# A change to a kernel

A Trainium2 kernel in Tile. Each change is traced through the code before it is run; then its result is given, and at the end why.

## The inputs

From the reference program:

~~~python
D_MODEL = 1024
BATCH = 1
SEQ = 512
DEPTH = 1
N_MEM = 256
MIX_WIDTH = D_MODEL
ML_HEADS = 4
ML_WIDTH = MIX_WIDTH // 2
ML_HEAD_DIM = ML_WIDTH // ML_HEADS
ML_CHUNK = 64
ML_CONV = 4
SWA_HEAD_DIM = 64
SWA_WIDTH = MIX_WIDTH - ML_WIDTH
SWA_HEADS = SWA_WIDTH // SWA_HEAD_DIM
SWA_KV_HEADS = SWA_HEADS // 4
SWA_GROUP = SWA_HEADS // SWA_KV_HEADS
SWA_KV_WIDTH = SWA_KV_HEADS * SWA_HEAD_DIM
WINDOW = 128
BLOCK = 128
REL_BUCKETS = 32
REL_MAX_DIST = 128
XA_HEADS = 4
XA_HEAD_DIM = D_MODEL // XA_HEADS
D_FF = 256 * ((8 * D_MODEL // 3 + 255) // 256)
FFN_CONV = 3
ALPHA = (2.0 * DEPTH) ** 0.25
BETA = (8.0 * DEPTH) ** -0.25
EPS = 1e-5
IN_SPLITS = (2 * ML_WIDTH, 3 * ML_WIDTH, 4 * ML_WIDTH, 4 * ML_WIDTH + ML_HEADS, 4 * ML_WIDTH + 2 * ML_HEADS, 4 * ML_WIDTH + 2 * ML_HEADS + SWA_WIDTH, 4 * ML_WIDTH + 2 * ML_HEADS + SWA_WIDTH + SWA_KV_WIDTH)
N_IN = IN_SPLITS[-1] + SWA_KV_WIDTH
f32 = jnp.float32
D_MIX = D_MODEL
N_MIXERS = 4
GROUP_W = D_MIX // N_MIXERS
def setup_inputs(seed=0):
    out = dict(first_inputs(seed))
    for name, value in second_inputs(seed + 1).items():
        if name != "x":
            out[name + "_2"] = value
    return out
def setup_inputs(seed=0):
    import zlib
    import numpy as np
    out = dict(_drawn_inputs(seed))
    spreads = {}
    factors = {'ml_conv_b': 8.0,
     'ml_i_bias': 64.0,
     'ml_norm_g': 3.741,
     'swa_sinks': 8.0,
     'ffn_conv_b': 4.314,
     'conf_dw_b_2': 3.701,
     'conf_gn_g_2': 2.727,
     'conf_gn_b_2': 7.859,
     'lru_ba_2': 46.579,
     'lru_bx_2': 22.977,
     'lru_conv_b_2': 3.304}
    for name, (base, spread) in spreads.items():
        noise = np.random.default_rng([zlib.crc32(name.encode()), seed]).standard_normal(out[name].shape)
        drawn = base * np.exp(spread * noise) if base else spread * noise
        out[name] = __import__('jax').numpy.asarray(drawn.astype(out[name].dtype))
    for name, factor in factors.items():
        out[name] = (out[name] * factor).astype(out[name].dtype)
    return out
~~~

## The kernel

This version passes the check below. Parts that the changes do not touch are left out, as marked.

~~~python
import math
from contextlib import ExitStack
import concourse.bass as bass
import concourse.tile as tile
from concourse import mybir
from concourse._compat import with_exitstack
F32 = mybir.dt.float32
F32R = mybir.dt.float32r
AF = mybir.ActivationFunctionType
OP = mybir.AluOpType
AX = mybir.AxisListType
PSUM = bass.MemoryType.PSUM
P = 128
T = 512
NT = T // P
D = 1024
KC = D // P
D_FF = 2816
D_FF2 = 4096
N_MEM = 256
ALPHA = 2.0 ** 0.25
LN_EPS = 1e-5
RMS_EPS = 1e-6
NEG = -1.0e30
# ... lines 25 to 27 left out
def t5_bucket(n):
    if n < T5_EXACT:
        return n
    b = T5_EXACT + int(math.log(n / T5_EXACT) / math.log(T5_MAX / T5_EXACT) * (T5_BUCKETS - T5_EXACT))
    return min(b, T5_BUCKETS - 1)
@with_exitstack
def tile_two_blocks(ctx: ExitStack, tc: tile.TileContext, a: dict, out: bass.AP, dbg=None):
    nc = tc.nc
    pe, act, dve, pool, sp = nc.tensor, nc.scalar, nc.vector, nc.gpsimd, nc.sync
    def open_pool(name, side="left", space=None, bufs=1):
        kw = {"space": space} if space is not None else {"side": side}
        return tc.alloc_tile_pool(name=name, bufs=bufs, reuse_waits="tile", **kw)
    def bcast_rows(ap, n):
        return bass.AP(tensor=ap.tensor, offset=ap.offset, ap=[[0, n]] + [list(d) for d in ap.ap])
# ... lines 42 to 47 left out
    psum = open_pool("psum", space=PSUM)
    class Banks:
        def __init__(self, **roles):
            self.roles = {r: list(b) for r, b in roles.items()}
            self.held = []
        def tile(self, shape, dtype, name, tag, bufs, hold=False):
            banks = self.roles[tag]
            assert bufs == len(banks)
            b = next(b for b in banks if b not in self.held)
            banks.remove(b)
            banks.append(b)
            if hold:
                self.held.append(b)
            return psum.tile(shape, dtype, name=name, tag=f"bank{b}", bufs=1)
        def free(self, n):
            del self.held[:n]
    ident = consts.tile([P, P], F32, name="ident")
    dve.memset(ident, 1.0)
    pool.affine_select(ident, ident, pattern=[[1, P]], compare_op=OP.is_equal, fill=0.0, base=0,
                       channel_multiplier=-1)
    mhalf = consts.tile([P, 8], F32, name="mhalf")
    dve.memset(mhalf, -0.5)
    eps_t = consts.tile([P, 1], F32, name="eps_t")
    dve.memset(eps_t, LN_EPS)
    RAWB, WB = 3, 5
    def raw_tile(name):
        return rawp.tile([P, 2112], F32, name=name, tag="raw", bufs=RAWB)
    def w_tile(name):
        return wpool.tile([P, 1024], F32R, name=name, tag=name, bufs=WB)
    def load_cols(w, c0, n):
        v = raw_tile("rawc")[:, :KC * n].rearrange("p (k c) -> p k c", k=KC)
        sp.dma_start(v, w[:, c0:c0 + n].rearrange("(k p) c -> p k c", p=P))
        return v
    def load_rows(w, k0, m=2):
        v = raw_tile("rawr")[:, :m * D].rearrange("p (k c) -> p k c", k=m)
        sp.dma_start(v, w[k0 * P:(k0 + m) * P, :].rearrange("(k p) c -> p k c", p=P))
        return v
    def split(hi, lo, src):
        act.activation(hi, src, AF.Copy)
        dve.tensor_sub(lo, src, hi.bitcast(F32))
    def split_w(src, pl=None):
        shape = list(src.shape)
        n = 1
        for s in shape[1:]:
            n *= s
        if pl is None:
            hi = w_tile("wh")[:, :n]
            lo = w_tile("wl")[:, :n]
        else:
            pl, i = pl
            hi = pl.tile([P, n], F32R, name=f"wxh{i}")
            lo = pl.tile([P, n], F32R, name=f"wxl{i}")
        if len(shape) == 3:
            hi = hi.rearrange("p (k c) -> p k c", k=shape[1])
            lo = lo.rearrange("p (k c) -> p k c", k=shape[1])
        split(hi, lo, src)
        return hi, lo
    def act_set(pl, name, shift=0):
        return tuple(pl.tile([P, KC * T + 64], F32R, name=name + i, tag="a" + i)[:, shift:shift + KC * T]
                     .rearrange("p (k t) -> p k t", k=KC) for i in "hl")
    def mm3(ps, wh, wl, xh, xl, first, last):
        pe.matmul(ps, wh, xh, start=first, stop=False)
        pe.matmul(ps, wh, xl, start=False, stop=False)
        pe.matmul(ps, wl, xh, start=False, stop=last)
    def cm_mm(ps, w, A, sl):
        for k in range(KC):
            mm3(ps[:, sl] if sl is not None else ps, w[0][:, k, :], w[1][:, k, :],
                A[0][:, k, sl if sl is not None else slice(None)],
                A[1][:, k, sl if sl is not None else slice(None)], k == 0, k == KC - 1)
    FULL, LOWER, UPPER = slice(0, T), slice(0, T // 2), slice(T // 2, T)
    bg = []
    def pump(n):
        for _ in range(min(n, len(bg))):
            bg.pop(0)()
    def cm_phase(psp, tag, bufs, chunks, A, skew, between=(), rate=0):
        open_ = []
        for i, (src, evac) in enumerate(chunks):
            w = split_w(src())
            ps = psp.tile([P, T], F32, name="cm", tag=tag, bufs=bufs, hold=i < skew)
            if i < skew:
                cm_mm(ps, w, A, LOWER)
                open_.append((ps, w, evac))
                if i in AT:
                    between[AT.index(i)]()
                if i == skew - 1:
                    for ps, w, evac in open_:
                        cm_mm(ps, w, A, UPPER)
                        evac(ps)
                    psp.free(skew)
            else:
                cm_mm(ps, w, A, FULL)
                evac(ps)
                pump(rate)
    def col_blocks(w, c0, n, per=256):
        blocks = {}
        srcs = []
        for j in range(n // P):
            def get(j=j):
                b = j * P // per
                if b not in blocks:
                    blocks[b] = load_cols(w, c0 + b * per, min(per, n - b * per))
                o = j * P - b * per
                return blocks[b][:, :, o:o + P]
            srcs.append(get)
        return srcs
    def tm_cols(ws, A, tts, n, psp, tag, bufs, per_bank, evac):
        for t0 in tts[::per_bank]:
            ps = psp.tile([P, T], F32, name="tmc", tag=tag, bufs=bufs)
# ... lines 156 to 166 left out
    LATE = 4
    SK = 5
    AT = (2, 3)
    def tm_phase(psp, w, order, getA, on_tile, finish, groups, tail, before_tail, cut=None):
        ps = [[psp.tile([P, T], F32, name="tm", tag="mm", bufs=8, hold=True) for _ in range(2)] for _ in range(NT)]
        n = len(order)
        rows = {}
        def row(i):
            if i % 2 == 0:
                rows[i // 2] = load_rows(w, order[i])
            return rows[i // 2][:, i % 2, :]
        def step(t, i, wk):
            xh, xl = getA(order[i], t)
            wh, wl = wk
            for h in range(2):
                c = slice(h * T, (h + 1) * T)
                pe.matmul(ps[t][h], xh, wh[:, c], start=i == 0, stop=False)
                pe.matmul(ps[t][h], xh, wl[:, c], start=False, stop=False)
            for h in range(2):
                c = slice(h * T, (h + 1) * T)
                pe.matmul(ps[t][h], xl, wh[:, c], start=False, stop=i == n - 1)
# ... lines 188 to 216 left out
    def tm_rotate(psp, w, A, on_tile, finish, groups):
        ps = [[psp.tile([P, T], F32, name="tm", tag="mm", bufs=8, hold=True) for _ in range(2)] for _ in range(NT)]
        live = []
# ... lines 220 to 246 left out
    def to_cm(psp, tag, bufs, src, A, t, kc=KC):
        for h in range(kc // 4):
            ps = psp.tile([P, 4, P], F32, name="tr", tag=tag, bufs=bufs)
            for j in range(4):
                pe.transpose(ps[:, j, :], src[:, (h * 4 + j) * P:(h * 4 + j + 1) * P], ident)
            split(A[0][:, h * 4:h * 4 + 4, t * P:(t + 1) * P], A[1][:, h * 4:h * 4 + 4, t * P:(t + 1) * P], ps)
    def load_rows_of(srcs, raw, c0, w, queue):
        r = 0
        for s in srcs:
            queue.dma_start(raw[r:r + s.shape[0], :w], s[:, c0:c0 + w])
            r += s.shape[0]
        return r
    def load_vectors(pl, psp, tag, bufs, srcs, n, dst, queue=act, loaded=None):
# ... lines 260 to 262 left out
        for c0 in range(0, n, step):
# ... lines 264 to 269 left out
            while j < w // P:
                m = min(per, w // P - j)
                ps = psp.tile([P, T], F32, name="vps", tag=tag, bufs=bufs)
# ... lines 273 to 278 left out
    def rsqrt(pl, src, n, eps):
        t = pl.tile([P, n], F32, name="rs_e", tag="rs_e", bufs=4)
        r = pl.tile([P, n], F32, name="rs_r", tag="rs_r", bufs=4)
        dve.tensor_scalar(t, src, eps, None, op0=OP.add)
        pool.tensor_tensor(r, t, mhalf[:, :n], op=OP.pow)
        return r
    def dump(name, ap):
        if dbg is not None:
            dbg(nc, name, ap)
    w_in = a["w_in"][0]
    A0 = act_set(apool0, "x")
    psm = Banks(mm=(0, 1, 2), s=(3, 4), pt=(5, 6), o=(7,))
    warm = consts.tile([P, 1], F32, name="warm")
# ... lines 292 to 295 left out
    def grow(tag, bufs):
        return mlq.tile([P, T], F32, name="grow", tag=tag, bufs=bufs)[0:4, :]
# ... lines 298 to 300 left out
    xr = [ml.tile([P, 2080], F32, name="xraw", tag=tag)[:, :2 * D].rearrange("p (t c) -> p t c", t=2)
          for tag in ("og", "vml")]
    kvg = raw_tile("kvg").rearrange("p (k c) -> p k c", k=KC)
    def load_x(t):
        sp.dma_start(xr[t // 2][:, t % 2, :], x_in[t * P:(t + 1) * P, :])
# ... lines 306 to 315 left out
    rbT = consts.tile([8, T5_BUCKETS], F32, name="rbT")
    sp.dma_start(rbT, a["rel_bias"].rearrange("b h -> h b"))
    swo = ml.tile([P, 4, T], F32, name="swo")
    rows_t = swo.rearrange("p a b -> p (a b)")
    mlw_rows, pv_rows, vfwd = rows_t[0:5, 0:D], rows_t[0:46, D:D + 256], rows_t[0:8, 1280:1664]
    MLW = [a["ml_conv_w"][0], a["ml_conv_b"]]
    PV = [a["conf_dw_w_2"][0], a["conf_dw_b_2"], a["conf_gn_g_2"], a["conf_gn_b_2"], a["sconv_w_2"][0],
          a["lru_conv_w_2"][0], a["lru_conv_b_2"], a["lru_ba_2"], a["lru_bx_2"], a["lru_lam_2"]]
    load_rows_of(MLW, mlw_rows, 0, D, sp)
    gb = consts.tile([4, 2], F32, name="gb")
    sp.dma_start(gb[:, 0:1], a["ml_i_bias"][0].rearrange("(h o) -> h o", o=1))
    sp.dma_start(gb[:, 1:2], a["ml_f_bias"][0].rearrange("(h o) -> h o", o=1))
    nsink = consts.tile([P, 8], F32, name="nsink")
# ... lines 329 to 341 left out
    swb = sw.tile([P, 8, 256], F32, name="swb")
    pool.dma_start(swb, bass.AP(tensor=vd.tensor, offset=vd.offset, ap=[[1, P], [384, 8], [1, 256]]))
    swb = swb[:, :, ::-1]
    normg = sw.tile([P, T], F32, name="normg")
    sp.dma_start(normg, bcast_rows(a["ml_norm_g"][0], P))
    load_rows_of(PV, pv_rows, 0, 256, sp)
    swkt = [[sw.tile([P, P + T], F32R, name=f"swk{j}{i}") for i in range(2)] for j in range(2)]
    swv = [[sw.tile([P, 2, P], F32R, name=f"swv{t}{i}") for i in range(2)] for t in range(NT)]
    swk = [sw.tile([P, 2, 2, P], F32, name="swk", tag="swptl", bufs=2) for _ in range(2)]
    swk = [swk[t // 2][:, t % 2] for t in range(NT)]
    gates = [sw.tile([P, 8], F32, name=f"gates{t}") for t in range(NT)]
    def kv_evac(t, ps):
        kin = ps[:, 0:128].rearrange("p (j o d) -> p j o d", j=2, o=1).to_broadcast([P, 2, 2, 64])
        vin = ps[:, 128:256].rearrange("p (j o d) -> p j o d", j=2, o=1).to_broadcast([P, 2, 2, 64])
        dve.tensor_copy(gates[t], ps[:, 256:264])
        dve.tensor_copy(swk[t].rearrange("p j (u d) -> p j u d", u=2), kin)
        split(*[v.rearrange("p j (u d) -> p j u d", u=2) for v in swv[t]], vin)
# ... lines 359 to 362 left out
        wh, wl = [w_tile(n)[:, :(k1 - k0) * 264].rearrange("p (k c) -> p k c", k=k1 - k0) for n in ("wh", "wl")]
# ... lines 364 to 367 left out
    AHEAD = ((1,), (2, 3), (), ())
# ... lines 369 to 373 left out
    mlw = consts.tile([P, KC, 5], F32, name="mlw")
# ... lines 375 to 380 left out
    for j in range(2):
        ps = psm.tile([P, T], F32, name="ktr", tag="pt", bufs=2)
# ... lines 383 to 386 left out
    for g in range(2):
        ps = psm.tile([P, T], F32, name="gtr", tag="pt", bufs=2)
# ... lines 389 to 391 left out
    arows = ml.tile([P, 2080], F32, name="arows", tag="og")[0:4, :1280].rearrange("p (b c) -> p b c", b=10)
# ... lines 393 to 398 left out
    act.activation(ga, ga, AF.Exp, scale=-1.0)
    act.activation(ga, ga, AF.Ln, bias=1.0)
# ... lines 401 to 412 left out
    act.activation(em, em, AF.Exp, scale=-1.0)
    BL = {}
# ... lines 415 to 422 left out
    ps = psm.tile([P, 14, 4], F32, name="actr", tag="pt", bufs=2)
# ... lines 424 to 427 left out
    acol = ml.tile([P, 14, 4], F32, name="acol")
# ... lines 429 to 431 left out
    for _ in range(2):
        pair = ml.tile([P, 1280], F32R, name="swq", tag="pm", bufs=2)
        swq += [pair[:, 0:T], pair[:, T:2 * T]]
    swq += [ml.tile([P, T], F32R, name="swq", tag=tag, bufs=b) for tag, b in (("mle", 2), ("mle", 2), ("hn", 1), ("mb", 1))]
    def sq_evac(c):
        def f(ps):
            for e in range(2):
                q = swq[2 * c + e]
                r, o = slice(64 * e, 64 * e + 64), slice(64 - 64 * e, 128 - 64 * e)
                act.activation(q[r, :], ps[r, :], AF.Copy)
                dve.tensor_sub(q[o, :], ps[r, :], q[r, :].bitcast(F32))
        return f
    cm_phase(psm, "mm", 3, [(lambda c=c: sq_w[c], sq_evac(c)) for c in range(4)], A0, 0)
    def sw_group(n, j):
        kbs = [0, 1] if n else [1]
        lo = 0 if n else P
        pts = {}
        Ps = []
        for cc in range(2):
            c = 2 * j + cc
            s = psm.tile([P, 2, 256], F32, name="sws", tag="s", bufs=2)
# ... lines 453 to 456 left out
            L = sw.tile([P, 2, 256], F32, name="swl", tag="swl", bufs=3)
            st = sw.tile([P, 5, 2], F32, name="swst", tag="swst", bufs=4)
# ... lines 459 to 472 left out
        for kb in kbs:
            pt = psm.tile([P, 4, P], F32, name="swpt", tag="pt", bufs=2)
            for h in range(4):
                pe.transpose(pt[:, h, :], Ps[h // 2][:, h % 2, kb * P:(kb + 1) * P], ident)
            pts[kb] = (sw.tile([P, 4, P], F32R, name="swpth", tag="swpth", bufs=2),
                       sw.tile([P, 4, P], F32R, name="swptl", tag="swptl", bufs=2))
            split(*pts[kb], pt)
        o = psm.tile([P, 2, 2, P], F32, name="swop", tag="o", bufs=1)
        for i, kb in enumerate(kbs):
# ... lines 482 to 487 left out
    NV = 31 + 3 + 3 + 4 + 4
    pv = consts.tile([P, 2, NV], F32, name="pv")
    load_vectors(consts, psm, "pt", 2, PV, 256, pv, loaded=pv_rows)
    DWB, GNG, GNB, SCW, LCW, LCB, LBA, LBX, LAM = 31, 32, 33, 34, 37, 41, 42, 43, 44
    half = consts.tile([P, 2, 31], F32, name="half")
    dve.tensor_scalar(half, pv[:, :, 0:31], 0.5, None, op0=OP.mult)
    gnh = consts.tile([P, 2, 2], F32, name="gnh")
    dve.tensor_scalar(gnh, pv[:, :, GNG:GNB + 1], 0.5, None, op0=OP.mult)
    lbh = consts.tile([P, 2, 2], F32, name="lbh")
    dve.tensor_scalar(lbh, pv[:, :, LBA:LBX + 1], 0.5, None, op0=OP.mult)
    spl = consts.tile([P, 2, 2], F32, name="spl")
# ... lines 499 to 510 left out
    og = ml.tile([P, 2080], F32, name="og", tag="og")[:, :NT * T].rearrange("p (t c) -> p t c", t=NT)
    vml = ml.tile([P, 2080], F32, name="vml", tag="vml").rearrange("p (t h c) -> p t h c", t=NT, h=4)
    pool.memset(vml[:, :, :, 128:130], 1.0)
    def v_evac(b):
        def f(t0, ps):
            for u in range(2):
                act.activation(vml[:, t0 + u, 2 * b:2 * b + 2, 0:128],
                               ps[:, u * 256:(u + 1) * 256].rearrange("p (h d) -> p h d", h=2), AF.Copy)
        return f
    def o_evac(b):
        def f(t0, ps):
            th = mlq.tile([P, 2, 256], F32, name="oth", tag="cy", bufs=2)
            act.activation(th, ps.rearrange("p (u c) -> p u c", u=2), AF.Tanh, scale=0.5)
            for u in range(2):
                dve.scalar_tensor_tensor(og[:, t0 + u, b * 256:(b + 1) * 256], th[:, u, :], 1.0,
                                         normg[:, b * 256:(b + 1) * 256], op0=OP.add, op1=OP.mult)
        return f
    def tm_block(w, c0, A, tt_n, psp, tag, bufs, evac):
        v = load_cols(w, c0, 256)
        ws = [split_w(v[:, k:k + 4, :]) for k in (0, 4)]
        tm_cols([(ws[k // 4][0][:, k % 4, :], ws[k // 4][1][:, k % 4, :]) for k in range(KC)], A, range(tt_n), 256,
                psp, tag, bufs, 2, evac)
    qk = {}
    def conv4(dst, ps, w, taps, y):
        K = taps
        act.activation(y, ps, AF.Identity, scale=w[:, K - 1:K], bias=w[:, K:K + 1])
        for j in range(K - 2, -1, -1):
            s = K - 1 - j
            dve.scalar_tensor_tensor(dst[:, s:], ps[:, :T - s], w[:, j:j + 1], y[:, s:], op0=OP.mult, op1=OP.add)
    def qk_evac(c):
        def f(ps):
            y = mlq.tile([P, T], F32, name="cy", tag="cy", bufs=2)
            th = mlq.tile([P, T], F32, name="cth", tag="cth", bufs=2)
            conv4(y, ps, mlw[:, c, :], 4, y)
            act.activation(th, y, AF.Tanh, scale=0.5)
            q = mlq.tile([P, T], F32, name="qk", tag="qk", bufs=4)
            dve.scalar_tensor_tensor(q, th, 1.0, y, op0=OP.add, op1=OP.mult)
            qk[c] = q
        return f
# ... lines 550 to 557 left out
    HS = None
    def ml_head(h):
        q, k = qk[h], qk[4 + h]
        mb = ml.tile([P, T], F32, name="mb", tag="mb", bufs=1)
# ... lines 562 to 564 left out
        Pm = ml.tile([P, 1280], F32, name="pm", tag="pm", bufs=2)
        for S in range(NT):
            n = T - S * P
            off[S] = o
            st = psm.tile([P, T], F32, name="mls", tag="s", bufs=2)
            pe.matmul(st[:, :n], k[:, S * P:(S + 1) * P], q[:, S * P:], start=True, stop=True)
            E = ml.tile([P, T], F32, name="mle", tag="mle", bufs=2)
# ... lines 572 to 579 left out
        hn = ml.tile([P, NT, P], F32, name="hn", tag="hn", bufs=1)
        mv = ml.tile([P, NT, 2], F32, name="mv", tag="mv", bufs=2)
        dn = ml.tile([P, NT], F32, name="dn", tag="dn", bufs=2)
        nums = []
        for t2 in range(2):
            num = psm.tile([P, 2, 256], F32, name="num", tag="pt", bufs=2)
            nums.append(num)
            for u in range(2):
# ... lines 588 to 591 left out
                bs = ml.tile([P, 6], F32, name="bs", tag="bs", bufs=4)
# ... lines 593 to 597 left out
        f = ml.tile([P, NT], F32, name="mf", tag="mf", bufs=2)
# ... lines 599 to 606 left out
        ps = psm.tile([P, T], F32, name="htr", tag="pt", bufs=2)
# ... lines 608 to 616 left out
    xkh, xkl = [xkv.tile([P, KC, N_MEM], F32R, name=f"xk{i}") for i in range(2)]
# ... lines 618 to 623 left out
    MKH = (0, 0, 2, 4)
    def mem_key(c):
        w = split_w(ksrc[c]())
        ps = psm.tile([P, T], F32, name="mk", tag="mm", bufs=3)[:, :N_MEM]
        for k in range(KC):
            mm3(ps, w[0][:, k, :], w[1][:, k, :], M1[0][:, k, :N_MEM], M1[1][:, k, :N_MEM], k == 0, k == KC - 1)
        split(xkh[:, c, :], xkl[:, c, :], ps)
    for h in range(4):
        ps = ml_head(h)
# ... lines 633 to 639 left out
        if h == 0:
            h0s = mlq.tile([P, T], F32, name="h0s", tag="cth", bufs=2)
# ... lines 642 to 652 left out
    xvh, xvl = [xvp.tile([P, 2, D], F32R, name=f"xv{i}") for i in range(2)]
# ... lines 654 to 660 left out
    X = xp.tile([P, NT, D], F32, name="X")
    lnp = open_pool("ln", side="right")
    def gain(name):
        g = lnp.tile([P, D], F32, name="g_" + name, tag="gain", bufs=2)
        sp.dma_start(g, bcast_rows(a[name][0], P))
        return g
    def ln_stats(z):
        bs = lnp.tile([P, 2, 6], F32, name="lnbs", tag="lnbs", bufs=3)
        mv = lnp.tile([P, 2], F32, name="lnmv", tag="lnmv", bufs=3)
        for h in range(2):
            dve.bn_stats(bs[:, h, :], z[:, h * T:(h + 1) * T])
        dve.bn_aggr(mv, bs)
        return mv, rsqrt(lnp, mv[:, 1:2], 1, LN_EPS)
    def post_ln(g, b, t, ps):
        z = X[:, t, :]
        for h in range(2):
            c = slice(h * T, (h + 1) * T)
            dve.scalar_tensor_tensor(z[:, c], z[:, c], ALPHA, ps[h], op0=OP.mult, op1=OP.add)
        mv, r = ln_stats(z)
        dve.scalar_tensor_tensor(z, z, mv[:, 0:1], g, op0=OP.subtract, op1=OP.mult)
        dve.scalar_tensor_tensor(z, z, r, b, op0=OP.mult, op1=OP.add)
    for t in range(NT):
        act.dma_start(X[:, t, :], x_in[t * P:(t + 1) * P, :])
    def chunk_tile(A):
        return lambda k, t: (A[0][:, k, t * P:(t + 1) * P], A[1][:, k, t * P:(t + 1) * P])
# ... lines 686 to 688 left out
    def after1(t, ps):
        post_ln(g1, b1, t, ps)
    def finish1(t):
        to_cm(psl, "mm", 8, X[:, t, :], X1, t)
    def extra_pool(name, side="right"):
        pls = []
        def f():
            pls.append(open_pool(name, side=side))
            return pls[0]
        f.release = lambda: pls[0].release()
        return f
# ... lines 700 to 702 left out
    def xa_scores(h):
        Es = []
        for t2 in range(2):
            s = psx.tile([P, 2, N_MEM], F32, name="xs", tag="s", bufs=2)
# ... lines 707 to 712 left out
            st = xa.tile([P, 3, 2], F32, name="xst", tag="xst", bufs=4)
            dve.reduce_max(st[:, 0, :], s, axis=AX.X)
            dve.tensor_scalar(st[:, 0, :], st[:, 0, :], -0.0625, None, op0=OP.mult)
            E = xa.tile([P, 2, N_MEM], F32, name="xe", tag="xe", bufs=4)
# ... lines 717 to 724 left out
    def xa_values(h, Es):
        pts = []
        for mc in range(2):
            pt = psx.tile([P, NT, P], F32, name="xpt", tag="pt", bufs=2)
            for t in range(NT):
                pe.transpose(pt[:, t, :], Es[t // 2][:, t % 2, mc * P:(mc + 1) * P], ident)
            pts.append([xa.tile([P, T], F32R, name="xpts", tag=f"xpts{i}", bufs=3) for i in range(2)])
            split(pts[mc][0], pts[mc][1], pt.rearrange("p a b -> p (a b)"))
        for dc in range(2):
            o = psx.tile([P, T], F32, name="xo", tag="o", bufs=2)
# ... lines 735 to 739 left out
    def q_evac(c):
        return lambda ps: split(H2[0][:, c, :], H2[1][:, c, :], ps)
# ... lines 742 to 746 left out
    fw = consts.tile([P, 2 * D_FF // P, 4], F32, name="fw")
    def q_chunk(c):
        cm_phase(psx, "mm", 2, [(srcs[c], q_evac(c))], X1, 0)
# ... lines 750 to 766 left out
    lnp.tile([P, 56], F32, name="pad")
# ... lines 768 to 770 left out
    def after2(t, ps):
        post_ln(g2, b2, t, ps)
    def finish2(t):
        to_cm(psl, "mm", 8, X[:, t, :], X2, t)
# ... lines 775 to 780 left out
    NF = D_FF // P
    ND = 8
    NA = 6
    hid = [(ffa if j < NA else ff).tile([P, T], F32, name=f"hid{j}") for j in range(NF - ND)]
    HD = act_set(apool0, "hd")
    pend = {}
    def up_evac(c):
        def f(ps):
            y = ffa.tile([P, T], F32, name="uy", tag="uy", bufs=4)
            conv4(y, ps, fw[:, c, :], 3, y)
            if c < NF:
                act.activation(y, y, AF.Gelu_apprx_tanh)
                pend[c] = y
                return
            j = c - NF
            g = pend.pop(j)
            if j < NF - ND:
                dve.tensor_mul(hid[j], g, y)
            else:
                dve.tensor_mul(y, g, y)
                split(HD[0][:, j - (NF - ND), :], HD[1][:, j - (NF - ND), :], y)
# ... lines 802 to 804 left out
    chunks = []
# ... lines 806 to 815 left out
        def getA(k, t):
            if k >= n - ND:
                A, j = direct, k - (n - ND)
            else:
                i, j = place(k)
                if i not in cache:
                    cache[i] = (sets(i), set())
                A, done = cache[i]
                if j not in done:
                    done.add(j)
                    split(A[0][:, j, :], A[1][:, j, :], hid[k])
            return A[0][:, j, t * P:(t + 1) * P], A[1][:, j, t * P:(t + 1) * P]
# ... lines 828 to 833 left out
    gm = lnp.tile([P, D], F32, name="g_pm")
    sp.dma_start(gm, bcast_rows(a["pre_mix_g_2"][0], P))
    X3L = [None]
    def rms_scale(pl, srcs, junk):
        ss = pl.tile([P, 2], F32, name="ss", tag="ss", bufs=4)
        for h in range(2):
            act.activation(junk[:, h * T:(h + 1) * T], srcs[h], AF.Square, scale=1.0 / 32.0, accum_out=ss[:, h:h + 1])
        v = pl.tile([P, 1], F32, name="ssv", tag="ssv", bufs=4)
        dve.scalar_tensor_tensor(v, ss[:, 0:1], RMS_EPS, ss[:, 1:2], op0=OP.add, op1=OP.add)
        r = pl.tile([P, 1], F32, name="ssr", tag="ssr", bufs=4)
        pool.tensor_tensor(r, v, mhalf[:, 0:1], op=OP.pow)
        return r
    hxs = {}
    def rms_next(pl, t, g):
        z = X[:, t, :]
        hxs[t] = pl.tile([P, D], F32, name="hx", tag="hx", bufs=2)
        r = rms_scale(pl, [z[:, 0:T], z[:, T:]], hxs[t])
        dve.scalar_tensor_tensor(hxs[t], z, r, g, op0=OP.mult, op1=OP.mult)
    def after3(t, ps):
        post_ln(g3, b3, t, ps)
        rms_next(lnp, t, gm)
    def finish3(t):
        if X3L[0] is None:
            X3L[0] = act_set(apool1, "x3")
        to_cm(psl, "mm", 8, hxs[t], X3L[0], t)
    wx = extra_pool("wx3", side="left")
    def tail3():
        ffa.release()
        return wx()
    fin = tm_phase(psl, a["ffn_w_down"][0], order, getA, after3, finish3, [[0], [1], [2], [3]], 7, tail3)
    wx.release()
    ff.release()
    X3 = X3L[0]
    w_in2 = a["w_in_2"][0]
    mx = open_pool("mix2")
    H3 = act_set(apool0, "h3")
    bd = mx.tile([P, 2, 2, P], F32, name="bd")
    pool.memset(bd, 0.0)
    for i, w in enumerate((a["lru_wa_2"][0], a["lru_wx_2"][0])):
        for c in range(2):
            for g in range(2):
                act.dma_start(bd[64 * g:64 * g + 64, i, c, 64 * g:64 * g + 64], w[2 * c + g])
    gmean = mx.tile([P, P], F32, name="gmean")
    pool.memset(gmean, 0.0)
    for g in range(2):
        pool.memset(gmean[64 * g:64 * g + 64, 64 * g:64 * g + 64], 1.0 / 64.0)
    def tmp():
        return mx.tile([P, T], F32, name="tmp", tag="tmp", bufs=6)
    zp = [mx.tile([P, 30 + T], F32, name=f"zp{c}") for c in range(2)]
    th_g = {}
    for c in range(2):
        pool.memset(zp[c][:, 0:30], 0.0)
    def cgate_evac(c):
        def f(ps):
            th_g[c] = tmp()
            act.activation(th_g[c], ps, AF.Tanh, scale=0.5)
        return f
    def cval_evac(c):
        return lambda ps: dve.scalar_tensor_tensor(zp[c][:, 30:], th_g[c], 1.0, ps, op0=OP.add, op1=OP.mult)
    xc = [mx.tile([P, T], F32, name=f"xc{c}") for c in range(2)]
    def xr_evac(c):
        return lambda ps: conv4(xc[c], ps, pv[:, c, LCW:LCB + 1], 4, xc[c])
    HALF = (slice(0, 64), slice(64, 128))
    def aq_evac(c):
        def f(ps):
            for e in range(2):
                q, r = aq(2 * c + e), HALF[e]
                act.activation(q[r, :], ps[r, :], AF.Copy, scale=qscale[r, c:c + 1])
                dve.scalar_tensor_tensor(q[HALF[1 - e], :], ps[r, :], qscale[r, c:c + 1], q[r, :].bitcast(F32),
                                         op0=OP.mult, op1=OP.subtract)
        return f
    def ak_evac(c):
        def f(ps):
            for e in range(2):
                (kh, kl), r = ak(2 * c + e), HALF[e]
                act.activation(kh[r, :], ps[r, :], AF.Copy)
                dve.tensor_sub(kl[r, :], ps[r, :], kh[r, :].bitcast(F32))
                for k in (kh, kl):
                    act.activation(k[HALF[1 - e], :], k[r, :].bitcast(F32), AF.Copy)
        return f
    cs, cx = {}, {}
    def sc_c(c):
        def f(ps):
            cs[c], cx[c] = tmp(), tmp()
            act.activation(cs[c], ps, AF.Copy)
        return f
    def sc_x(c):
        def f(ps):
            dve.tensor_mul(cx[c], cs[c], ps)
            w = pv[:, c, SCW:SCW + 3]
            act.activation(cs[c], cx[c], AF.Copy, scale=w[:, 2:3])
            for j in (1, 0):
                s = 2 - j
                dve.scalar_tensor_tensor(cs[c][:, s:], cx[c][:, :T - s], w[:, j:j + 1], cs[c][:, s:],
                                         op0=OP.mult, op1=OP.add)
        return f
    def sc_b(c):
        def f(ps):
            dve.tensor_mul(cx[c], cs[c], ps)
            split(H3[0][:, 2 + c, :], H3[1][:, 2 + c, :], cx[c])
        return f
    gl = {}
    def gl_evac(c):
        def f(ps):
            gl[c] = tmp()
            act.activation(gl[c], ps, AF.Gelu_apprx_tanh)
        return f
# ... lines 941 to 944 left out
    aks = col_blocks(w_in2, 1536, 256)
    sb = col_blocks(w_in2, 512, 256)
    sc = col_blocks(w_in2, 768, 256)
    sx = col_blocks(w_in2, 1024, 256)
    lg = col_blocks(w_in2, 2304, 256)
    acc = [mx.tile([P, T], F32, name=f"cacc{c}") for c in range(2)]
    def taps(c):
        z, w = zp[c], half[:, c, :]
        bg.append(lambda: dve.tensor_scalar(acc[c], z[:, 0:T], w[:, 0:1], pv[:, c, DWB:DWB + 1],
                                            op0=OP.mult, op1=OP.add))
        for j in range(1, 31):
            bg.append(lambda j=j: dve.scalar_tensor_tensor(acc[c], z[:, j:j + T], w[:, j:j + 1], acc[c],
                                                           op0=OP.mult, op1=OP.add))
    sq, var = {}, {}
    def conf_mean():
        for c in (1, 0):
            ps = psm.tile([P, T], F32, name="cmu", tag="mm", bufs=3)
            pe.matmul(ps, gmean, acc[c], start=True, stop=True)
            dve.tensor_sub(acc[c], acc[c], ps)
            sq[c] = tmp()
            act.activation(sq[c], acc[c], AF.Square)
    def conf_norm():
        for c in (1, 0):
            var[c] = psm.tile([P, T], F32, name="cva", tag="mm", bufs=3)
            pe.matmul(var[c], gmean, sq[c], start=True, stop=True)
        for c in (1, 0):
            act.activation(sq[c], var[c], AF.Ln, bias=eps_t)
        for c in (1, 0):
            act.activation(sq[c], sq[c], AF.Exp, scale=-0.5)
            dve.tensor_mul(acc[c], acc[c], sq[c])
            act.activation(acc[c], acc[c], AF.Identity, scale=gnh[:, c, 0:1], bias=gnh[:, c, 1:2])
        for c in (1, 0):
            act.activation(sq[c], acc[c], AF.Tanh)
            dve.scalar_tensor_tensor(acc[c], sq[c], 1.0, acc[c], op0=OP.add, op1=OP.mult)
            split(H3[0][:, c, :], H3[1][:, c, :], acc[c])
    def lru(c):
        ths, lps = [], []
        for i in range(2):
            ps = psm.tile([P, T], F32, name="lps", tag="mm", bufs=3)
            pe.matmul(ps, bd[:, i, c, :], xc[c], start=True, stop=True)
            th = tmp()
            act.activation(th, ps, AF.Tanh, scale=0.5, bias=lbh[:, c, i:i + 1])
            ths.append(th)
            lps.append(ps)
        tn = tmp()
        n1 = nsp[:, c:c + 1]
        act.activation(tn, ths[0], AF.Tanh, scale=n1, bias=n1)
        act.activation(ths[0], ths[0], AF.Exp, scale=n1, bias=n1)
        av_ = ths[0]
        dve.tensor_mul(lps[0], av_, av_)
        dve.scalar_tensor_tensor(tn, lps[0], 1.0, tn, op0=OP.add, op1=OP.mult)
        act.activation(tn, tn, AF.Sqrt, scale=-0.25)
        dve.scalar_tensor_tensor(ths[1], ths[1], 1.0, xc[c], op0=OP.add, op1=OP.mult)
        dve.tensor_mul(tn, tn, ths[1])
        dve.tensor_tensor_scan(xc[c], av_, tn, 0.0, op0=OP.mult, op1=OP.add)
        dve.tensor_mul(xc[c], xc[c], gl[c])
        split(H3[0][:, 6 + c, :], H3[1][:, 6 + c, :], xc[c])
    def at_head(h):
        pts = m2.tile([P, NT, T], F32, name="apts", tag="apts", bufs=1)
        for i in range(NT):
            n = (i + 1) * P
            s = psm.tile([P, T], F32, name="as", tag="s", bufs=2)
            m = max(n, 256)
            for j in range(2):
                pe.matmul(s[:, :m], aq(h)[:, i * P:(i + 1) * P], ak(h)[j][:, :m], start=j == 0, stop=j == 1)
            L = m2.tile([P, T], F32, name="aL", tag="aL", bufs=2)
            st = m2.tile([P, 3], F32, name="ast", tag="ast", bufs=4)
            dve.tensor_tensor_reduce(L[:, :n], s[:, :n], ab[:, T - n:], scale=-0.25 ** (h + 1), scalar=-NEG,
                                     op0=OP.add, op1=OP.min, accum_out=st[:, 0:1])
            act.activation(L[:, :n], L[:, :n], AF.Exp, scale=-1.0, bias=st[:, 0:1], accum_out=st[:, 1:2])
            dve.reciprocal(st[:, 2:3], st[:, 1:2])
            dve.tensor_scalar(L[:, :n], L[:, :n], st[:, 2:3], None, op0=OP.mult)
            pt = psm.tile([P, NT, P], F32, name="apt", tag="pt", bufs=2)
            for kb in range(i + 1):
                pe.transpose(pt[:, kb, :], L[:, kb * P:(kb + 1) * P], ident)
            (act.copy if i % 2 else dve.tensor_copy)(pts[:, 0:i + 1, i * P:(i + 1) * P], pt[:, 0:i + 1, :])
        return pts
    chunks = ([(cg[c], cgate_evac(c)) for c in range(2)] + [(cv[c], cval_evac(c)) for c in range(2)]
              + [(lg[c], gl_evac(c)) for c in range(2)] + [(lx[c], xr_evac(c)) for c in range(2)])
    cm_phase(psl, "mm", 8, chunks[:5], X3, SK, fin)
    for c in (1, 0):
        taps(c)
    dump("x3", X)
    lnp.release()
    psm = Banks(mm=(0, 1, 2), s=(3, 4), pt=(5, 6), o=(7,))
    MM = (psm, "mm", 3)
    m2 = open_pool("mix2b")
    ab = m2.tile([P, T], F32, name="ab")
    pool.iota(ab, pattern=[[1, T]], base=-384, channel_multiplier=-1, allow_small_or_imprecise_dtypes=True)
    pool.affine_select(ab[:, 384:], ab[:, 384:], pattern=[[-1, P]], compare_op=OP.is_ge, fill=NEG, base=0,
                       channel_multiplier=1)
    qscale = m2.tile([P, 2], F32, name="qscale")
    for h in range(4):
        pool.memset(qscale[64 * (h % 2):64 * (h % 2) + 64, h // 2:h // 2 + 1], 0.125 * 4.0 ** (h + 1))
    akp = m2.tile([P, 2, 2, T], F32R, name="akp")
    def aq(h):
        return H3[h % 2][:, 4 + h // 2, :]
    def ak(h):
        return [H3[i][:, h, :] if h < 2 else akp[:, h - 2, i, :] for i in range(2)]
    av = m2.tile([P, NT, 256], F32, name="av")
    def av_evac(t0, ps):
        act.activation(av[:, t0:t0 + 2, :], ps.rearrange("p (u c) -> p u c", u=2), AF.Copy)
        pump(RATE)
    RATE = 5
    ATT = [(aqs[c], aq_evac(c)) for c in range(2)] + [(aks[c], ak_evac(c)) for c in range(2)]
    cm_phase(*MM, ATT, X3, 0, rate=RATE)
    tm_block(w_in2, 1792, X3, NT, *MM, av_evac)
    rest = chunks[5:]
    for c in range(2):
        rest += [(sc[c], sc_c(c)), (sx[c], sc_x(c)), (sb[c], sc_b(c))]
    cuts = (0, 3, 4, 6, len(rest))
    for c in range(2):
        o = psm.tile([P, T], F32, name="ao", tag="o", bufs=1)
        for e in range(2):
            h = 2 * c + e
            pts = at_head(h)
            for kb in range(NT):
                pe.matmul(o[64 * e:64 * e + 64, kb * P:], av[:, kb, h * 64:(h + 1) * 64], pts[:, kb, kb * P:],
                          start=kb == 0, stop=kb == NT - 1)
            cm_phase(*MM, rest[cuts[h]:cuts[h + 1]], X3, 0, rate=RATE)
            if h in (0, 1):
                lru(h)
            if h == 2:
                pump(len(bg))
                conf_mean()
            if h == 3:
                conf_norm()
        split(H3[0][:, 4 + c, :], H3[1][:, 4 + c, :], o)
    dump("h3h", H3[0].bitcast(F32))
    m2.release()
    mx.release()
    lnp = open_pool("ln4", side="right")
    lnp.tile([P, 32], F32, name="pad")
    psl = Banks(mm=range(8))
    gq = lnp.tile([P, D], F32, name="g_postmix")
    sp.dma_start(gq, bcast_rows(a["post_mix_g_2"][0], P))
    gm = lnp.tile([P, D], F32, name="g_premlp")
    sp.dma_start(gm, bcast_rows(a["pre_mlp_g_2"][0], P))
    X4 = act_set(apool1, "x4")
    def add_rms(pl, t, g, ps, dst):
        tmp = pl.tile([P, D], F32, name="art", tag="art", bufs=2)
        r = rms_scale(pl, ps, tmp)
        for h in range(2):
            c = slice(h * T, (h + 1) * T)
            dve.scalar_tensor_tensor(tmp[:, c], ps[h], r, g[:, c], op0=OP.mult, op1=OP.mult)
        dve.tensor_add(dst, X[:, t, :], tmp)
    def after4(t, ps):
        add_rms(lnp, t, gq, ps, X[:, t, :])
        rms_next(lnp, t, gm)
    def finish4(t):
        to_cm(psl, "mm", 8, hxs[t], X4, t)
# ... lines 1096 to 1100 left out
    NF = D_FF2 // P
    ND = 8
    hid = [mp.tile([P, T], F32, name=f"mh{j}") for j in range(8)]
    MD = act_set(apool0, "md")
    def w1_evac(j):
        def f(ps):
            if j < NF - ND:
                h = hid[j]
            else:
                h = mpa.tile([P, T], F32, name="mht", tag="mht", bufs=2)
            act.activation(h, ps, AF.Relu)
            dve.tensor_mul(h, h, h)
            if j >= NF - ND:
                split(MD[0][:, j - (NF - ND), :], MD[1][:, j - (NF - ND), :], h)
        return f
# ... lines 1116 to 1120 left out
    hid += [mpa.tile([P, T], F32, name=f"mh{j}") for j in range(8, NF - ND)]
# ... lines 1122 to 1128 left out
    def after5(t, ps):
        lnq, gl5 = late["pool"], late["gain"]
        last = t == NT - 1
        tmp = lnq.tile([P, D], F32, name="a5", tag="a5", bufs=2)
        ss = lnq.tile([P, 4], F32, name="s5", tag="s5", bufs=2)
        y = X[:, t, :]
        cut = CUT5 if last else CUT5[:1] + [(1, 0, T)]
        for i, (h, c0, c1) in enumerate(cut):
            c = slice(h * T + c0, h * T + c1)
            sq = lnq.tile([P, T], F32, name="q5", tag="q5", bufs=2)
# ... lines 1139 to 1144 left out
        r = lnq.tile([P, 1], F32, name="r5", tag="r5", bufs=2)
# ... lines 1146 to 1154 left out
    def tail5():
        mpa.release()
        late["pool"] = open_pool("ln5", side="right")
        late["gain"] = late["pool"].tile([P, D], F32, name="g_postmlp")
        sp.dma_start(late["gain"], bcast_rows(a["post_mlp_g_2"][0], P))
        return wx()
# ... lines 1161 to 1172 left out
_INS = ['x', 'mem', 'rel_bias', 'w_in', 'ml_conv_w', 'ml_conv_b', 'ml_i_bias', 'ml_f_bias', 'ml_norm_g', 'swa_sinks',
# ... lines 1174 to 1178 left out
_OUTS = [((1, 512, 1024), 'float32')]
def kernel(**inputs):
# ... lines 1181 to 1187 left out
    for name in _INS:
        v = _np.ascontiguousarray(inputs[name])
        arrays[f"in_{name}_dram"] = v
        args[name] = nc.dram_tensor(f"in_{name}_dram", v.shape, _mybir.dt.from_np(v.dtype), kind="ExternalInput").ap()
    outs = []
    for i, (shape, dtype) in enumerate(_OUTS):
        dt = _mybir.dt.from_np(_np.dtype(dtype))
        outs.append(nc.dram_tensor(f"out_{i}_dram", shape, dt, kind="ExternalOutput").ap())
# ... lines 1196 to 1200 left out
~~~

## The check

Each version is built for the chip and then run in the instruction-level simulator with its race detector on. The run must end, and the outputs must be finite and agree with the reference within bounds. A version can fail by a data race, a semaphore race, a deadlock, NaN or inf, wrong values, a read of memory that it has not written, or a refusal by the build. The simulator fills memory that was never written with NaN and refuses most reads of bytes that still belong to an earlier tile. Tile gives a tile its slot at its first write; tiles of one tag take their slots in the order in which the code first writes them, while other ready work may be reordered; a deadlock over slots is found when the kernel is built. The race detector takes semaphore waits and drains, with what follows from them, as order. Queue order serves between TensorE's matmuls and transposes, except in the row-tile case below; on another engine it does not order a compute instruction's write after an earlier compute instruction's read, whatever the distance. It also counts as data races, when nothing orders them, two engines on one PSUM bank and 32-partition quadrant, reads included; two matmuls from different row tiles of one tiling mode into one bank and quadrant; and two Pool instructions in which different Q7 cores both read or both write the same 16 partitions, the cores being counted from each operand's start partition. A wait on an engine's compute instruction covers its earlier compute instructions. Most reads of SBUF or PSUM bytes last written under another tensor's name are refused, padding included.

## Change 1, to the kernel above

~~~diff
--- before.py
+++ after.py
@@ -948,15 +948,30 @@
     sx = col_blocks(w_in2, 1024, 256)
     lg = col_blocks(w_in2, 2304, 256)
     acc = [mx.tile([P, T], F32, name=f"cacc{c}") for c in range(2)]
-    def taps(c):
-        z, w = zp[c], half[:, c, :]
-        bg.append(lambda: dve.tensor_scalar(acc[c], z[:, 0:T], w[:, 0:1], pv[:, c, DWB:DWB + 1],
-                                            op0=OP.mult, op1=OP.add))
-        for j in range(1, 31):
-            bg.append(lambda j=j: dve.scalar_tensor_tensor(acc[c], z[:, j:j + T], w[:, j:j + 1], acc[c],
-                                                           op0=OP.mult, op1=OP.add))
+    accd = mx.tile([P, T], F32, name="caccd")
+    NDMA = {0: 0, 1: 16}
+    def dma_tap(z, w, j):
+        first = j == 31 - NDMA[1]
+        dst = accd if first else mx.tile([P, T], F32, name="ctap", tag="ctap", bufs=2)
+        act.activation(dst, z[:, j:j + T], AF.Copy, scale=w[:, j:j + 1])
+        if not first:
+            pool.dma_start(accd, dst, accum_op=OP.add)
+    def taps():
+        on_dve, on_dma = [], []
+        for c in (1, 0):
+            z, w = zp[c], half[:, c, :]
+            on_dve.append(lambda z=z, w=w, c=c: dve.tensor_scalar(acc[c], z[:, 0:T], w[:, 0:1], pv[:, c, DWB:DWB + 1],
+                                                                 op0=OP.mult, op1=OP.add))
+            for j in range(1, 31 - NDMA[c]):
+                on_dve.append(lambda z=z, w=w, c=c, j=j: dve.scalar_tensor_tensor(
+                    acc[c], z[:, j:j + T], w[:, j:j + 1], acc[c], op0=OP.mult, op1=OP.add))
+            on_dma += [lambda z=z, w=w, j=j: dma_tap(z, w, j) for j in range(31 - NDMA[c], 31)]
+        while on_dve or on_dma:
+            bg.extend(on_dma[:1] + on_dve[:3])
+            del on_dma[:1], on_dve[:3]
     sq, var = {}, {}
     def conf_mean():
+        dve.tensor_add(acc[1], acc[1], accd)
         for c in (1, 0):
             ps = psm.tile([P, T], F32, name="cmu", tag="mm", bufs=3)
             pe.matmul(ps, gmean, acc[c], start=True, stop=True)
@@ -991,7 +1006,7 @@
         act.activation(tn, ths[0], AF.Tanh, scale=n1, bias=n1)
         act.activation(ths[0], ths[0], AF.Exp, scale=n1, bias=n1)
         av_ = ths[0]
-        dve.tensor_mul(lps[0], av_, av_)
+        act.activation(lps[0], av_, AF.Square)
         dve.scalar_tensor_tensor(tn, lps[0], 1.0, tn, op0=OP.add, op1=OP.mult)
         act.activation(tn, tn, AF.Sqrt, scale=-0.25)
         dve.scalar_tensor_tensor(ths[1], ths[1], 1.0, xc[c], op0=OP.add, op1=OP.mult)
@@ -999,31 +1014,10 @@
         dve.tensor_tensor_scan(xc[c], av_, tn, 0.0, op0=OP.mult, op1=OP.add)
         dve.tensor_mul(xc[c], xc[c], gl[c])
         split(H3[0][:, 6 + c, :], H3[1][:, 6 + c, :], xc[c])
-    def at_head(h):
-        pts = m2.tile([P, NT, T], F32, name="apts", tag="apts", bufs=1)
-        for i in range(NT):
-            n = (i + 1) * P
-            s = psm.tile([P, T], F32, name="as", tag="s", bufs=2)
-            m = max(n, 256)
-            for j in range(2):
-                pe.matmul(s[:, :m], aq(h)[:, i * P:(i + 1) * P], ak(h)[j][:, :m], start=j == 0, stop=j == 1)
-            L = m2.tile([P, T], F32, name="aL", tag="aL", bufs=2)
-            st = m2.tile([P, 3], F32, name="ast", tag="ast", bufs=4)
-            dve.tensor_tensor_reduce(L[:, :n], s[:, :n], ab[:, T - n:], scale=-0.25 ** (h + 1), scalar=-NEG,
-                                     op0=OP.add, op1=OP.min, accum_out=st[:, 0:1])
-            act.activation(L[:, :n], L[:, :n], AF.Exp, scale=-1.0, bias=st[:, 0:1], accum_out=st[:, 1:2])
-            dve.reciprocal(st[:, 2:3], st[:, 1:2])
-            dve.tensor_scalar(L[:, :n], L[:, :n], st[:, 2:3], None, op0=OP.mult)
-            pt = psm.tile([P, NT, P], F32, name="apt", tag="pt", bufs=2)
-            for kb in range(i + 1):
-                pe.transpose(pt[:, kb, :], L[:, kb * P:(kb + 1) * P], ident)
-            (act.copy if i % 2 else dve.tensor_copy)(pts[:, 0:i + 1, i * P:(i + 1) * P], pt[:, 0:i + 1, :])
-        return pts
     chunks = ([(cg[c], cgate_evac(c)) for c in range(2)] + [(cv[c], cval_evac(c)) for c in range(2)]
               + [(lg[c], gl_evac(c)) for c in range(2)] + [(lx[c], xr_evac(c)) for c in range(2)])
     cm_phase(psl, "mm", 8, chunks[:5], X3, SK, fin)
-    for c in (1, 0):
-        taps(c)
+    taps()
     dump("x3", X)
     lnp.release()
     psm = Banks(mm=(0, 1, 2), s=(3, 4), pt=(5, 6), o=(7,))
@@ -1036,40 +1030,95 @@
     qscale = m2.tile([P, 2], F32, name="qscale")
     for h in range(4):
         pool.memset(qscale[64 * (h % 2):64 * (h % 2) + 64, h // 2:h // 2 + 1], 0.125 * 4.0 ** (h + 1))
-    akp = m2.tile([P, 2, 2, T], F32R, name="akp")
     def aq(h):
         return H3[h % 2][:, 4 + h // 2, :]
     def ak(h):
-        return [H3[i][:, h, :] if h < 2 else akp[:, h - 2, i, :] for i in range(2)]
-    av = m2.tile([P, NT, 256], F32, name="av")
+        return [H3[i][:, h, :] for i in range(2)]
+    av = m2.tile([P, NT, 4, P], F32R, name="av")
     def av_evac(t0, ps):
-        act.activation(av[:, t0:t0 + 2, :], ps.rearrange("p (u c) -> p u c", u=2), AF.Copy)
+        v = av[:, t0:t0 + 2].rearrange("p u h d -> p (u h) d")
+        split(v[:, :, 0:64], v[:, :, 64:P], ps.rearrange("p (u d) -> p u d", d=64))
         pump(RATE)
     RATE = 5
     ATT = [(aqs[c], aq_evac(c)) for c in range(2)] + [(aks[c], ak_evac(c)) for c in range(2)]
     cm_phase(*MM, ATT, X3, 0, rate=RATE)
     tm_block(w_in2, 1792, X3, NT, *MM, av_evac)
-    rest = chunks[5:]
-    for c in range(2):
-        rest += [(sc[c], sc_c(c)), (sx[c], sc_x(c)), (sb[c], sc_b(c))]
-    cuts = (0, 3, 4, 6, len(rest))
-    for c in range(2):
-        o = psm.tile([P, T], F32, name="ao", tag="o", bufs=1)
-        for e in range(2):
-            h = 2 * c + e
-            pts = at_head(h)
-            for kb in range(NT):
-                pe.matmul(o[64 * e:64 * e + 64, kb * P:], av[:, kb, h * 64:(h + 1) * 64], pts[:, kb, kb * P:],
-                          start=kb == 0, stop=kb == NT - 1)
-            cm_phase(*MM, rest[cuts[h]:cuts[h + 1]], X3, 0, rate=RATE)
-            if h in (0, 1):
-                lru(h)
-            if h == 2:
-                pump(len(bg))
-                conf_mean()
-            if h == 3:
-                conf_norm()
-        split(H3[0][:, 4 + c, :], H3[1][:, 4 + c, :], o)
+    rest = chunks[5:] + [(sc[0], sc_c(0)), (sx[0], sc_x(0)), (sc[1], sc_c(1)), (sx[1], sc_x(1)),
+                         (sb[0], sc_b(0)), (sb[1], sc_b(1))]
+    def stream():
+        for n, (src, evac) in enumerate(rest):
+            w = split_w(src())
+            ps = psm.tile([P, T], F32, name="cm", tag="mm", bufs=3)
+            for k in range(KC):
+                mm3(ps, w[0][:, k, :], w[1][:, k, :], X3[0][:, k, :], X3[1][:, k, :], k == 0, k == KC - 1)
+                if k == KC - 1:
+                    evac(ps)
+                    if n in (3, 5):
+                        lru((n - 3) // 2)
+                yield
+    filler = stream()
+    ptp = [m2.tile([P, 2, 2 * p + 2, 256], F32R, name=f"apts{p}") for p in range(2)]
+    for p in range(2):
+        pool.memset(ptp[p][:, :, 2 * p + 1, 0:P].bitcast(F32), 0.0)
+    Ls, os_, osum = {}, {}, {}
+    def at_scores(h, i):
+        n = (i + 1) * P
+        s = psm.tile([P, T], F32, name="as", tag="s", bufs=2)
+        m = max(n, 256)
+        for j in range(2):
+            pe.matmul(s[:, :m], aq(h)[:, i * P:(i + 1) * P], ak(h)[j][:, :m], start=j == 0, stop=j == 1)
+        L = m2.tile([P, T], F32, name="aL", tag="aL", bufs=2)
+        st = m2.tile([P, 3], F32, name="ast", tag="ast", bufs=4)
+        dve.tensor_tensor_reduce(L[:, :n], s[:, :n], ab[:, T - n:], scale=-0.25 ** (h + 1), scalar=-NEG,
+                                 op0=OP.add, op1=OP.min, accum_out=st[:, 0:1])
+        act.activation(L[:, :n], L[:, :n], AF.Exp, scale=-1.0, bias=st[:, 0:1], accum_out=st[:, 1:2])
+        dve.reciprocal(st[:, 2:3], st[:, 1:2])
+        act.activation(L[:, :n], L[:, :n], AF.Copy, scale=st[:, 2:3])
+        Ls[h, i] = L
+    def at_turn(h, i):
+        L = Ls.pop((h, i))
+        pt = psm.tile([P, NT, P], F32, name="apt", tag="pt", bufs=2)
+        for kb in range(i + 1):
+            pe.transpose(pt[:, kb, :], L[:, kb * P:(kb + 1) * P], ident)
+        d = ptp[i // 2][:, :, 0:i + 1, (i % 2) * P:(i % 2 + 1) * P]
+        split(d[:, 0], d[:, 1], pt[:, 0:i + 1, :])
+    def at_sum(h, p):
+        if p == 0:
+            os_[h] = psm.tile([P, T], F32, name="ao", tag="o", bufs=1)
+        o = os_[h]
+        for kb in range(2 * p + 2):
+            for i in range(2):
+                pe.matmul(o[:, p * 256:(p + 1) * 256], av[:, kb, h, :], ptp[p][:, i, kb, :],
+                          start=kb == 0 and i == 0, stop=kb == 2 * p + 1 and i == 1)
+        if p == 1:
+            c, e = h // 2, h % 2
+            low = tmp()[0:64, :]
+            act.copy(low, o[64:P, :])
+            if e == 0:
+                osum[c] = tmp()
+            dve.tensor_add(osum[c][64 * e:64 * e + 64, :], o[0:64, :], low)
+            if e == 1:
+                split(H3[0][:, 4 + c, :], H3[1][:, 4 + c, :], osum[c])
+    units = [(h, i) for h in range(4) for i in range(NT)]
+    N = len(units)
+    done = 0
+    for u in range(N + 2):
+        if u < N:
+            at_scores(*units[u])
+        upto = min((u + 1) * len(rest) * KC // N, len(rest) * KC)
+        for _ in range(upto - done):
+            next(filler)
+        done = upto
+        if 1 <= u <= N:
+            at_turn(*units[u - 1])
+        if u >= 2 and u % 2 == 1:
+            at_sum(units[u - 2][0], units[u - 2][1] // 2)
+        pump(2)
+    for _ in filler:
+        pass
+    pump(len(bg))
+    conf_mean()
+    conf_norm()
     dump("h3h", H3[0].bitcast(F32))
     m2.release()
     mx.release()
~~~

### Trace

1. Hunks in order.
 - `taps`/`dma_tap`: new tile `accd`, new tag `ctap` (2 slots) in `mx`. Sixteen taps of channel block 1 go through ACT and accumulating Pool DMAs; `conf_mean` adds `accd`.
 - `lru`: the square of `av_`, written into `lps[0]`, a PSUM bank, is made by ACT instead of DVE.
 - `at_head` and `akp` are removed; `ak` reads `H3` chunks 0..3 for all heads; `av` becomes F32R `[P, NT, 4, P]` holding hi and lo.
 - `stream` generator over `rest`, now 9 chunks with sc and sx of both halves before sb; `lru` is called after n = 3 and n = 5.
 - `ptp` tiles (F32R), `at_scores`, `at_turn`, `at_sum`, with new uses of `tmp()`, and the unit loop.

2. Taps. `NDMA = {0: 0, 1: 16}`: for c = 1 DVE takes j = 0..14 (15 items), the DMA path j = 15..30 (16). For c = 0 DVE takes all 31. So `on_dve` has 46 items and `on_dma` 16. `first` is j == 15, which writes `accd` whole by ACT; j = 16..30 accumulate. Is `accd` written before the first accumulate? j = 15 is appended first, so yes. Could two accumulates overlap? The Trainium skill's DMA page warns that a write landing between an accumulate's read and write is lost and says to wait on the earlier semaphore; each of these DMAs writes the same tile `accd`, and Tile tracks write-after-write on a tile and makes the semaphores. An accumulating DMA must come from GpSimd, and it does. `pump(len(bg))` precedes `conf_mean`, so all terms are in.

3. `act.activation(lps[0], av_, AF.Square)`: an fp32 write to PSUM by ACT, which is legal. The matmul's bank was read by the Tanh before; the tile dependency orders it. Closed.

4. `ak(2)` and `ak(3)` now live in `H3[i][:, 2:4, :]`, which `sc_b(c)` overwrites at chunk 2 + c. Is it overwritten before the scores have read it? Steps: 9 × 8 = 72, `upto = (u + 1) * 72 // 16`. The evacuation of n happens at step 8(n + 1).
 - n = 7 (sb0): step 64; u = 13 gives 63, u = 14 gives 67, so u = 14. Head 2's scores are u = 8..11. Earlier, so fine.
 - n = 8 (sb1): step 72, u = 15, after `at_scores(3, 3)` in the same pass. Fine.
 `aq` chunks 4 + c are overwritten by the split in `at_sum(1, 1)` at u = 9 and `at_sum(3, 1)` at u = 17; heads 0 and 1 were scored at u = 0..7. `conf_norm` writes chunks 0 and 1 at the end. No value is lost.

5. `ptp`. At u = 1, 2 units (0,0), (0,1) are turned; u = 3 sums `units[1]`, p = 0. At u = 3, 4 units (0,2), (0,3) are turned; u = 5 sums `units[3]`, p = 1. `at_turn(1, 0)` at u = 5 precedes `at_sum(0, 1)`, but it writes `ptp[0]`, whose sum was emitted at u = 3. Is the corner unwritten? For p, row block kb = 2p + 1 with even i is not turned, and the memset zeroes `[:, :, 2p+1, 0:P]`. Every byte the matmul reads is written. Last: u = 17 sums `units[15]`.

6. `at_sum` operands: `o` accumulates 128 output partitions, hi sums in 0..63 and lo in 64..127. `act.copy(low, o[64:P])` and the `tensor_add` from `o[0:64]` (one PSUM input) and `low` at partition 0 are legal. The p = 1 group's start clears bits of the bank, but the p = 0 group has finished and data stays.

7. Tag `tmp` in `mx`: `bufs=6`, unchanged. New users: `low` and `osum[c]`; among the moved users: `cs`, `cx`, the `lru` tiles. Can the live set outgrow six? List first writes in code order with last accessors:
 - `th_g[0]`, `th_g[1]`: dead after `cval_evac`.
 - `gl[0]`: written by chunk 4 (`chunks[:5]`), last read `dve.tensor_mul(xc[c], xc[c], gl[c])` near the end of `lru(0)`.
 - `gl[1]`: written at n = 0 (step 8, u = 1), last read in `lru(1)`.
 - u = 5, `at_sum(0, 1)`: e = 0, so `low` is written and then `osum[0]`. `low` dies after the add. `osum[0]` is next accessed by `at_sum(1, 1)` at u = 9: the second half-add and the split.
 - n = 3: step 32; u = 6 gives 31, u = 7 gives 36, so u = 7. `sc_c(0)` writes `cs[0]`, read again at n = 4 and n = 7. `cx[0]` is first written at n = 4.
 - Directly after, still at n = 3, `if n in (3, 5): lru((n - 3) // 2)` calls `lru(0)`: two `th`, then `tn`.

8. Count at the first write of `tn` in `lru(0)`: `gl[0]`, `gl[1]`, `osum[0]`, `cs[0]`, `ths[0]`, `ths[1]` hold all six slots, and `tn` is the seventh. Can any one be released without `tn`?
 - `ths[0]`: the Exp comes after the Tanh into `tn` and reads in place; its last reader is `tensor_tensor_scan(xc[c], av_, tn, ...)`, which needs `tn`.
 - `ths[1]`: last read by `tensor_mul(tn, tn, ths[1])`. Needs `tn`.
 - `gl[0]`: multiplied into `xc` after the scan. Needs `tn`.
 - `gl[1]`: waits for `lru(1)`, whose own tiles of this tag are first written later than `tn`.
 - `cs[0]`: `sc_x(0)` reads it and also writes `cx[0]`, a tile of this tag first written after `tn`.
 - `osum[0]`: its second add needs the `low` of u = 9, again first written after `tn` in this tag.
 Tiles of one tag are first written in code order, so none of these later tiles can overtake `tn`. All six holders depend on `tn`: a cycle.

9. Could reordering of other ready work rescue it? The order within the tag is fixed, and `osum[0]` at u = 5 precedes n = 3 at u = 7 in it, as does `gl[1]`. The old layout stayed within six: at `lru(0)` it held `gl[0]`, `gl[1]` and three, with no `osum` and no `cs[0]`; at `lru(1)` `gl[1]`, `cs[0]` and three. So the old constant was adequate for the old order, and the change adds two holders without raising it.

10. Other places. `stream` holds one `w` pair and one `mm` bank across yields; five weight slots and three banks cover it. Space: in `m2`, `akp` 8192, `apts` 8192 and `av` 4096 bytes become `av` 8192 and `ptp` 4096 + 8192, equal; `mx` gains 2048 + 4096 bytes. The total cannot be formed from the printed lines, so a space refusal is not shown.

11. Ranking. The accumulating DMAs are the riskiest new access as a race, and are ordered by the tile dependency. The slot cycle on `tmp` is certain on every schedule and met at the build, before any simulation. The forecast is a deadlock over slots of tag `tmp`, at `tn` of `lru(0)`.

Verdict before the run: it deadlocks (chance of passing: 4 in 100).

### Result

The version deadlocked.

~~~text
DeadlockException: Deadlock detected!
Tile rawr_8304 (needed by I-8305, InstDMACopy from kernel.py::83) is waiting for a slot of tag 'raw' of pool 'raw' (bufs=3); all of that tag's slots are held by rawr_8202, rawr_8236, rawr_8270.
Tile tmp_7740 (needed by I-7741, InstActivation from kernel.py::1006) is waiting for a slot of tag 'tmp' (without tag= or offset=, a tile's tag is its name) of pool 'mix2' (bufs=6); all of that tag's slots are held by tmp_7138, tmp_7508, tmp_7683, tmp_7729, tmp_7734, tmp_7738.
Tile cm_7833 (needed by I-7834, InstMatmult from kernel.py::109) is waiting for a slot of tag 'bank1' of pool 'psum' (bufs=1); all of that tag's slots are held by lps_7732.
Tile lps_7895 (needed by I-7896, InstMatmult from kernel.py::999) is waiting for a slot of tag 'bank0' of pool 'psum' (bufs=1); all of that tag's slots are held by cm_7758.
Tile cm_7990 (needed by I-7991, InstMatmult from kernel.py::109) is waiting for a slot of tag 'bank2' of pool 'psum' (bufs=1); all of that tag's slots are held by lps_7891.
Tile wh_8220 (needed by I-8222, InstActivation from kernel.py::86) is waiting for a slot of tag 'wh' (without tag= or offset=, a tile's tag is its name) of pool 'wsplit' (bufs=5); all of that tag's slots are held by wh_7829, wh_7911, wh_7986, wh_8065, wh_8204.
Tile ao_7956 (needed by I-7957, InstMatmult from kernel.py::1091) is waiting for a slot of tag 'bank7' of pool 'psum' (bufs=1); all of that tag's slots are held by ao_7777.
Tile apt_8113 (needed by I-8114, InstMatmult from kernel.py::1082) is waiting for a slot of tag 'bank5' of pool 'psum' (bufs=1); all of that tag's slots are held by apt_8030.
Tile apt_8128 (needed by I-8129, InstMatmult from kernel.py::1082) is waiting for a slot of tag 'bank6' of pool 'psum' (bufs=1); all of that tag's slots are held by apt_8079.
If the tiles on a line above must be live at the same time, raise bufs= for their tag or give some of them another tag.
[cut]
~~~

## Trying a fix

Step 8 found it: `tmp_7740` is the `tn` of `lru(0)`, and the six holders are its six tiles. `lru(1)` would also need seven: `gl[1]`, `cs[0]`, `cx[0]`, `cs[1]`, two `th` and `tn`. Moving `lru(0)` and freeing `cx` early needs no space.

~~~diff
--- before.py
+++ after.py
@@ -930,6 +930,6 @@
     def sc_b(c):
         def f(ps):
-            dve.tensor_mul(cx[c], cs[c], ps)
-            split(H3[0][:, 2 + c, :], H3[1][:, 2 + c, :], cx[c])
+            dve.tensor_mul(cs[c], cs[c], ps)
+            split(H3[0][:, 2 + c, :], H3[1][:, 2 + c, :], cs[c])
         return f
     gl = {}
@@ -1054,6 +1054,6 @@
                 if k == KC - 1:
                     evac(ps)
-                    if n in (3, 5):
-                        lru((n - 3) // 2)
+                    if n in (2, 5):
+                        lru((n - 2) // 3)
                 yield
     filler = stream()
~~~

`lru(0)` now runs at n = 2, u = 5, before `osum[0]` and `cs[0]`: five tiles of `tmp`. At n = 5, u = 10, `cx[0]` and `osum[0]` are dead, so `lru(1)` peaks at `gl[1]`, `cs[0]`, `cs[1]`, two `th` and `tn`: six. At u = 13 it is five. No byte is added. The remaining risk is a fault hidden until now, in the accumulating DMAs, the F32R zero fill or the left-out lines. Chance of passing: 77 in 100.

The patched version passed the check.

The run confirms that the slot cycle is gone; neither hunk was run alone, and nothing was run on a chip. The patch cures the fault for the check: the `tmp` tiles fit six slots. The in-place product waits for nothing new, and no part of the change is lost. "At u = 13 it is five" is false: `cx[1]` is last read at n = 6, u = 12, so four are live. `lru(1)` still leaves no slot spare.

## Why change 1 failed

The rule that decides the case is in the check's text: tiles of one tag are first written in code order, so a holder that needs a later tile of that tag cannot be released first.

Before the change, `cuts` ran `lru(0)` before `sc_c(0)` and `lru(1)` before `sc_x(0)`, with no `osum` in the tag. Each call then had five live tiles in six slots.

On a chip. The build stops while the instructions are being ordered, so no program exists and nothing reaches a chip.

The trace in hindsight. The forecast was right. Step 8 decided it: it showed that releasing each of the six holders needs `tn`, the very tile the message names. Step 7's schedule recounts correctly, and so do step 9's old counts. Step 8 stopped at the first cycle. The same count at `lru(1)` also gives seven. There `cs[0]` and `cx[0]` wait for `sc_b(0)`, which writes no new `tmp` tile, but whose matmuls need the bank of `lps[0]`, and that bank is released only after the product into `tn`. So removing `osum[0]` and `cs[0]` from `lru(0)` alone would not have been enough. The accumulating DMAs of step 2 are untouched in the patched version, and its pass bears that step out for the check. Step 10 left the space total open; the patched version adds no tile and was not refused for space.

To carry over. When a change interleaves phases that share one slot tag, list the tiles of that tag in first-write order and count those live at each new write. If the holders fill every slot and each one's last reader needs that write or a later one of the tag, the order deadlocks. Go on counting past the first such write.
